# A change to a kernel

A Trainium2 kernel in raw Bass. Each change is traced through the code before it is run; then its result is given, and at the end why.

## The inputs

From the reference program:

~~~python
D_MODEL = 2048
BATCH = 1
SEQ = 256
DEPTH = 2
DEC_BATCH = 8
DEC_SEQ = 8
PAST_LEN = 2048
PAGE_SIZE = 128
N_A_LAYERS = DEPTH // 2
N_B_LAYERS = DEPTH - N_A_LAYERS
HEAD_SIZE_A = 64
N_HEADS_A = D_MODEL // HEAD_SIZE_A
D_DECAY_LORA = max(32, int(round(1.8 * math.sqrt(D_MODEL) / 32)) * 32)
D_AAA_LORA = max(32, int(round(1.8 * math.sqrt(D_MODEL) / 32)) * 32)
HEAD_DIM_B = 128
N_HEADS_B = D_MODEL // HEAD_DIM_B
Q_BLOCK = 128
RMS_EPS = 1e-6
LNX_EPS = 64e-5
kernel_name = "rwkv7_yoco_stickbreaking_step"
_drawn_inputs = setup_inputs
def setup_inputs(seed: int = 0) -> dict:
    key = jax.random.key(seed)
    ks = jax.random.split(key, 32)
    f32 = jnp.float32
    D = D_MODEL
    nrm = lambda i, shape: jax.random.normal(ks[i], shape, f32)
    n_pages = PAST_LEN // PAGE_SIZE
    n_used = DEC_BATCH * n_pages
    n_pool = n_used + max(1, n_used // 4)
    page_table = jax.random.permutation(ks[6], n_pool)[:n_used].reshape(DEC_BATCH, n_pages).astype(jnp.int32)
    return {
        "x_prompt": nrm(0, (BATCH, SEQ, D)),
        "x_sample": nrm(1, (DEC_BATCH, DEC_SEQ, D)),
        "state_shift": nrm(2, (N_A_LAYERS, DEC_BATCH, D)),
        "state_wkv": 0.1 * nrm(3, (N_A_LAYERS, DEC_BATCH, N_HEADS_A, HEAD_SIZE_A, HEAD_SIZE_A)),
        "cache_k": nrm(4, (n_pool, PAGE_SIZE, N_HEADS_B, HEAD_DIM_B)),
        "cache_v": nrm(5, (n_pool, PAGE_SIZE, N_HEADS_B, HEAD_DIM_B)),
        "page_table": page_table,
        "a_norm": 1.0 + 0.02 * nrm(7, (N_A_LAYERS, D)),
        "a_mu": jax.random.uniform(ks[8], (N_A_LAYERS, 6, D), f32),
        "a_w_rkvg": nrm(9, (N_A_LAYERS, 4, D, D)) * D ** -0.5,
        "a_w0": jax.random.uniform(ks[10], (N_A_LAYERS, D), f32, minval=-3.0, maxval=1.0),
        "a_w1": nrm(11, (N_A_LAYERS, D, D_DECAY_LORA)) * D ** -0.5,
        "a_w2": nrm(12, (N_A_LAYERS, D_DECAY_LORA, D)) * 0.1 * D_DECAY_LORA ** -0.5,
        "a_a0": 0.1 * nrm(13, (N_A_LAYERS, D)),
        "a_a1": nrm(14, (N_A_LAYERS, D, D_AAA_LORA)) * D ** -0.5,
        "a_a2": nrm(15, (N_A_LAYERS, D_AAA_LORA, D)) * 0.1 * D_AAA_LORA ** -0.5,
        "a_k_k": 0.85 + 0.05 * nrm(16, (N_A_LAYERS, D)),
        "a_k_a": 1.0 + 0.05 * nrm(17, (N_A_LAYERS, D)),
        "a_r_k": 0.1 * nrm(18, (N_A_LAYERS, N_HEADS_A, HEAD_SIZE_A)),
        "a_lnx_g": 1.0 + 0.02 * nrm(19, (N_A_LAYERS, D)),
        "a_lnx_b": 0.02 * nrm(20, (N_A_LAYERS, D)),
        "a_w_o": nrm(21, (N_A_LAYERS, D, D)) * D ** -0.5,
        "kv_norm": 1.0 + 0.02 * nrm(22, (D,)),
        "w_kv": nrm(23, (D, 2 * D)) * D ** -0.5,
        "b_norm": 1.0 + 0.02 * nrm(24, (N_B_LAYERS, D)),
        "b_w_qg": nrm(25, (N_B_LAYERS, D, 2 * D)) * D ** -0.5,
        "b_logit_bias": jax.random.uniform(ks[28], (N_B_LAYERS, N_HEADS_B), f32, minval=-10.0, maxval=-4.0),
        "b_w_o": nrm(26, (N_B_LAYERS, D, D)) * D ** -0.5,
        "final_norm": 1.0 + 0.02 * nrm(27, (D,)),
    }
def setup_inputs(seed=0):
    import zlib
    import numpy as np
    out = dict(_drawn_inputs(seed))
    spreads = {}
    factors = {'a_w1': 5.793,
     'a_w2': 5.987,
     'a_k_k': 3.556,
     'a_lnx_g': 6.903,
     'a_lnx_b': 6.741,
     'kv_norm': 2.827,
     'b_norm': 8.0,
     'final_norm': 2.828}
    for name, (base, spread) in spreads.items():
        noise = np.random.default_rng([zlib.crc32(name.encode()), seed]).standard_normal(out[name].shape)
        drawn = base * np.exp(spread * noise) if base else spread * noise
        out[name] = __import__('jax').numpy.asarray(drawn.astype(out[name].dtype))
    for name, factor in factors.items():
        out[name] = (out[name] * factor).astype(out[name].dtype)
    return out
~~~

## The kernel

This version passes the check below. Parts that the changes do not touch are left out, as marked.

~~~python
import math
from contextlib import ExitStack
import concourse.bass as bass
from concourse import mybir
F32 = mybir.dt.float32
F32R = mybir.dt.float32r
I32 = mybir.dt.int32
ALU = mybir.AluOpType
ACT = mybir.ActivationFunctionType
P = 128
D = 2048
NM = D // P
SEQ, NB, TS = 256, 8, 8
TOK = SEQ + NB * TS
LORA = 96
# ... lines 16 to 22 left out
VECS = ["a_norm", "kv_norm", "b_norm", "final_norm", "mu0", "mu1", "mu2", "mu3", "mu4", "mu5",
        "w0", "a0", "k_k", "k_a", "r_k", "lnx_g", "lnx_b"]
VEC = {n: i for i, n in enumerate(VECS)}
# ... lines 26 to 36 left out
def weight_buffers(nc, ctx, c_):
    def sb(name, shape):
        return ctx.enter_context(nc.sbuf_tensor(c_.name(name), shape, F32))
    c_.wraw = sb("wraw", [P, 4, QC, GW])
    c_.stage = sb("stage", [P, 4, TOK])
    c_.sig = sb("sig", [P, 4, TOK])
    c_.xtmp = sb("xtmp", [P, 2, 4, TOK])
    c_.xsq = c_.xtmp[:, 0]
    c_.rs = sb("rs", [P, TOK])
def x_buffers(nc, ctx, c_):
    c_.xhi = ctx.enter_context(nc.sbuf_tensor(c_.name("xhi"), [P, NM, TOK], F32R))
    c_.xlo = ctx.enter_context(nc.sbuf_tensor(c_.name("xlo"), [P, NM, TOK], F32R))
# ... lines 49 to 56 left out
def store_group(c_, sp, n, grp, g_all, spilled):
    sp.wait_ge(c_.evacuated, 4 * g_all + 4 + LEAD)
    dst = c_.spill[SP_I[PROJ[n]]].rearrange("m p t -> p m t")[:, bass.ds(4 * grp, 4), :]
    sp.dma_start(dst, c_.stage[:]).then_inc(c_.stored, 16)
# ... lines 61 to 101 left out
def act_split(c_, act, g_all, q):
# ... lines 103 to 111 left out
    act.activation(c_.whi[:, q % 2], c_.wraw[:, q], ACT.Copy).then_inc(c_.whi_ready, 1)
def dve_split(c_, dve, g_all, q):
    dve.wait_ge(c_.whi_ready, 4 * g_all + q + 1)
    dve.tensor_tensor(c_.wlo[:, q % 2], c_.wraw[:, q], c_.whi[:, q % 2],
                      ALU.subtract).then_inc(c_.wlo_ready, 1)
def act_gate(c_, act, n, g_all):
    if n is None or PROJ[n] not in GATED:
        return
    for m in range(4):
        act.wait_ge(c_.bank_full, 4 * g_all + m + 1)
        act.wait_ge(c_.evacuated, 4 * g_all + m - 3 + LEAD)
        act.activation(c_.sig[:, m], c_.psP[:, m, 0:TOK], ACT.Sigmoid).then_inc(c_.sig_ready, 1)
def dve_evacuate(c_, dve, n, g_all, grp):
# ... lines 125 to 127 left out
    for m in range(4):
# ... lines 129 to 137 left out
        if name in GATED:
            before = 16 * sum(PROJ[i] in GATED for i in range(n))
            dve.wait_ge(c_.sig_ready, before + 4 * grp + m + 1)
            dve.tensor_tensor(c_.stage[:, m], ps, c_.sig[:, m], ALU.mult).then_inc(c_.evacuated, 1)
        else:
            dve.tensor_copy(c_.stage[:, m], ps).then_inc(c_.evacuated, 1)
def act_x_quarter(c_, act, j, q):
    act.wait_ge(c_.xtmp_ready, 4 * (j + 1))
    act.activation(c_.xhi[:, 4 * q:4 * q + 4], c_.xtmp[:, j % 2], ACT.Copy).then_inc(c_.xhi_ready, 1)
# ... lines 147 to 151 left out
def dve_x_low(c_, dve, j, q):
    dve.wait_ge(c_.xhi_ready, j + 1)
    dve.tensor_tensor(c_.xlo[:, 4 * q:4 * q + 4], c_.xtmp[:, j % 2], c_.xhi[:, 4 * q:4 * q + 4],
                      ALU.subtract).then_inc(c_.x_ready, 1)
def dve_x_quarter(c_, dve, j, q, source):
    dve_x_tmp(c_, dve, j, q, source)
    dve_x_low(c_, dve, j, q)
def act_projection(c_, act, n, prev, roll=None, rolled=None, first=None):
# ... lines 160 to 174 left out
    group(g0, prev, g0 - 1, before_1=last_quarter if rolled is not None else None,
          first=first)
    with act.Fori(1, 3) as grp:
        group(grp + g0, n, grp + g0 - 1)
    def roll_quarter(q):
        wait_chunk_used(c_, act, g0 + 3, q)
        act_x_quarter(c_, act, roll + q, q)
    group(g0 + 3, n, g0 + 2, after=roll_quarter if roll is not None else None)
def dve_projection(c_, dve, n, prev, roll=None, rolled=None, source=None, source_now=None, first=None):
    g0 = 4 * n
    for q in range(4):
        if first is not None:
            dve_x_quarter(c_, dve, first + q, q, source_now)
        dve_split(c_, dve, g0, q)
        if q == 0:
            dve_evacuate(c_, dve, prev, g0 - 1, 3)
            if rolled is not None:
                dve_x_quarter(c_, dve, rolled + 3, 3, source_now)
# ... lines 193 to 197 left out
    for q in range(4):
        dve_split(c_, dve, g0 + 3, q)
        if q == 0:
            dve_evacuate(c_, dve, n, g0 + 2, 2)
        if roll is not None and q >= 1:
# ... lines 203 to 209 stand in the diff
    for m in range(NM):
        pe.wait_ge(c_.sq_ready, NM * j + m + 1)
        pe.matmul(c_.psN[:, 0:TOK], c_.ones[:], c_.xsq[:, m % 2], start=(m == 0),
                  stop=(m == NM - 1)).then_inc(c_.sq_summed, 1)
def norm_rsqrt_act(c_, act, j):
# ... lines 215 to 221 stand in the diff
        v = VEC[gain] * NM + m
        return dve.scalar_tensor_tensor(out=out, in0=c_.resT[:, m], scalar=c_.vec[:, v:v + 1],
                                        in1=c_.rs[:], op0=ALU.mult, op1=ALU.mult)
    return source
def mixed(c_, p):
    def source(dve, out, m):
        v = VEC[f"mu{p}"] * NM + m
        return dve.scalar_tensor_tensor(out=out, in0=c_.delta[:, m], scalar=c_.vec[:, v:v + 1],
                                        in1=c_.hT[:, m], op0=ALU.mult, op1=ALU.add)
    return source
def opening(nc, c_, a):
    with ExitStack() as ctx:
        def sb(name, shape, dt=F32):
# ... lines 235 to 290 stand in the diff
                               base=0, pattern=[[-1, P]], channel_multiplier=1).then_inc(ident_made, 1)
        @block.vector
        def _(dve):
            dve.memset(c_.ones[:], 1.0).then_inc(const_made, 1)
# ... lines 295 to 391 stand in the diff
                    k = NM * j + m
                    last = pe.matmul(psL[0:LORA, j, 0:TOK], w1[:, j, m], c_.xtmp[:, (k // 4) % 2, k % 4],
                                     start=(m == 0), stop=(m == NM - 1))
                    last.then_inc(mix_used, 1)
            for j in range(2):
                pe.wait_ge(low_ready, j + 1)
                for m in range(NM):
# ... lines 399 to 405 stand in the diff
    c_.wlo = ctx.enter_context(nc.sbuf_tensor(c_.name("wlo"), [P, 2, QC, GW], F32R))
    c_.psP = ctx.enter_context(nc.psum_tensor(c_.name("psP"), [P, 4, 512], F32))
def mixing_projections(nc, c_, a):
    with ExitStack() as ctx:
# ... lines 410 to 412 left out
        def _(pool):
            make_masks(c_, pool)
        @block.sync
        def _(sp):
# ... lines 417 to 421 left out
        def _(pe):
            for n in range(4):
                pe_projection(c_, pe, n, 4 * n)
        @block.scalar
# ... lines 426 to 432 stand in the diff
            dve.sem_inc(c_.evacuated, LEAD)
            dve.sem_inc(c_.stored, 1)
# ... lines 435 to 441 stand in the diff
        self.sem, self.names, self.n, self.seen = sem, {x: i for i, x in enumerate(names)}, len(names), 0
    def wait(self, eng, name, it):
# ... lines 444 to 448 left out
HS = 64
# ... lines 450 to 454 left out
v.Bz t.abT v.D v.F t.akT v.AK t.Dt a.Dt g.ID g.BpP g.BpS t.Vn a.Vn t.D2 a.D2 t.rbT v.RB t.D2t
# ... lines 456 to 471 left out
    while any(place is not None for place, _ in ahead):
# ... lines 473 to 486 left out
class Lane:
    def __init__(self, nc, ctx, k):
        self.k = k
        def sb(name, shape):
            return ctx.enter_context(nc.sbuf_tensor(f"rw{k}_{name}", shape, F32))
        def sem(name):
            return ctx.enter_context(nc.semaphore(f"rw{k}_{name}"))
        self.ins = {x: sb("in_" + x, [P, TOK]) for x in ("r", "k", "v", "s", "a", "g")}
        T = self.T = {x: sb(x, [P, TOK]) for x in
                      ("cs", "csm", "Pc", "Pi", "Pm", "kk0", "sq", "rn", "kk", "Az", "Bz", "Kz", "Rz",
                       "k2", "rk", "Bp", "Kp", "D", "F", "Dt", "AK", "RB", "RK", "Vn", "Bn", "Kn",
                       "D2", "D2t", "D4t", "W1", "Y", "Yt", "Et")}
# ... lines 499 to 516 left out
def mask_buffers(nc, ctx, c_):
    def sb(name, shape):
        return ctx.enter_context(nc.sbuf_tensor("rw_" + name, shape, F32))
    c_.masks = ctx.enter_context(nc.semaphore("rw_masks"))
    c_.blk, c_.blkm, c_.I2 = sb("blk", [P, P]), sb("blkm", [P, P]), sb("I2", [P, HS])
    c_.mS, c_.mI, c_.mD, c_.mF, c_.keep = (sb(x, [P, TOK]) for x in ("mS", "mI", "mD", "mF", "keep"))
    c_.mB, c_.mJ = sb("mB", [P, NB, HS]), sb("mJ", [P, NB])
# ... lines 524 to 574 left out
    c_.n_masks = n[0]
# ... lines 576 to 583 left out
def recurrence(nc, c_, a):
    with ExitStack() as ctx:
        def sem(name):
            return ctx.enter_context(nc.semaphore("rw_" + name))
# ... lines 588 to 603 left out
        def _(sp):
# ... lines 605 to 607 left out
            def load_early(l, i, prior):
# ... lines 609 to 619 left out
                src = a["state_wkv"][0].rearrange("b (m h) v k -> m (h v) b k", h=2)
# ... lines 621 to 652 left out
        def _(pool):
            pool.wait_ge(masks, c_.n_masks)
            def prepare(l, i):
# ... lines 656 to 666 left out
                v.wait(pool, "D", i)
# ... lines 668 to 690 left out
            def run(l, i):
                mj = mJ[:].unsqueeze(2).to_broadcast([P, NB, HS])
                for name, out, src in (("Bx", l.Bx, "Bn"), ("Kx", l.Kx, "Kn")):
                    yield AT["g." + name]
                    l.a.wait(pool, src, i)
# ... lines 696 to 699 left out
        def _(act):
# ... lines 701 to 760 left out
        def _(dve):
# ... lines 762 to 887 left out
        def _(pe):
# ... lines 889 to 965 left out
            def run(l, i):
                T, ST, SA = l.T, l.ST, l.SA
                for name in [x[2:] for x in RUN if x[0] == "t"]:
# ... lines 969 to 998 left out
                    else:
# ... lines 1000 to 1006 left out
                        elif step == "SA":
                            need(l.v, f"U{c}", i)
                            heads(l, name, i, [(at(T["X"], c), l.U[:], 0, HS)])
                        elif step == "S":
                            need(l.v, f"SA{c}", i)
                            heads(l, name, i, [(at(T["Bn"], c), new[:], 0, HS),
                                               (at(T["Kn"], c), at(T["Vn"], c), 0, HS)])
# ... lines 1014 to 1017 left out
def middle(nc, c_, a):
    with ExitStack() as ctx:
        split_buffers(nc, ctx, c_)
        c_.psN = ctx.enter_context(nc.psum_tensor(c_.name("psN"), [P, 512], F32))
# ... lines 1022 to 1025 left out
        def _(sp):
            load_group(c_, sp, wo, 0, None)
            for n in (wo, kk, kv, q, g2):
                sp_projection(c_, sp, n, n + 1 if n < g2 else None, first_store=(n == wo))
                if n == kk:
                    sp.dma_start(c_.res_spill.rearrange("m p t -> p m t"), c_.resT[:]).then_inc(res_stored, 16)
            store_group(c_, sp, g2, 3, 4 * g2 + 3, None)
            sp.wait_ge(res_stored, 16)
            sp.wait_ge(c_.stored, 16 * 32 + 1)
# ... lines 1035 to 1041 stand in the diff
            pe_projection(c_, pe, g2, 20)
        @block.scalar
# ... lines 1044 to 1051 stand in the diff
            act_projection(c_, act, q, kv, rolled=20)
            act_projection(c_, act, g2, q)
            act_gate(c_, act, g2, 4 * g2 + 3)
        @block.vector
        def _(dve):
            dve_projection(c_, dve, wo, None)
            dve_evacuate(c_, dve, wo, 4 * wo + 3, 3)
            dve.wait_ge(c_.rs_ready, 2)
            dve_projection(c_, dve, kk, None, source_now=normed(c_, "kv_norm"), first=16)
            dve_projection(c_, dve, kv, kk, roll=20, source=normed(c_, "b_norm"))
            dve_projection(c_, dve, q, kv, rolled=20, source_now=normed(c_, "b_norm"))
# ... lines 1063 to 1066 left out
ZW = P + SEQ
# ... lines 1068 to 1070 left out
def prompt_attention(nc, c_, a):
    with ExitStack() as ctx:
        def sb(name, shape, dt=F32):
            return ctx.enter_context(nc.sbuf_tensor("pa_" + name, shape, dt))
        def sem(name):
            return ctx.enter_context(nc.semaphore("pa_" + name))
# ... lines 1077 to 1094 left out
        def _(sp):
            sp.dma_start(bcol[:], a["b_logit_bias"][0].rearrange("(h o) -> h o", o=1)).then_inc(b_in, 16)
# ... lines 1097 to 1106 left out
            def store(i):
                for x, buf, mark in (("k", kn, "kn"), ("v", vn, "vn")):
                    s.wait(sp, mark, i)
                    sp.sem_inc(passed, 1)
                    for tt in range(2):
                        dst = a[f"o_{x}_p"][0, tt * P:(tt + 1) * P]
                        sp.dma_start(dst[:, bass.ds(HG * i, HG), :], buf[:, :, tt]).then_inc(kv_stored, 16)
                    dst = a[f"o_{x}_s"].rearrange("b t h d -> (b t) h d")
                    sp.dma_start(dst[:, bass.ds(HG * i, HG), :], buf[0:NB * TS, :, 2]).then_inc(kv_stored, 16)
# ... lines 1116 to 1123 left out
        def _(pool):
# ... lines 1125 to 1149 left out
        def _(act):
# ... lines 1151 to 1174 left out
        def _(dve):
            dve.wait_ge(b_in, 16)
            dve.tensor_scalar(bdiag[:], c_.ident[0:NHB, 0:NHB], bcol[:, 0:1], None, ALU.mult).then_inc(bias_made, 1)
# ... lines 1178 to 1207 left out
        def _(pe):
# ... lines 1209 to 1213 left out
            def rows(name, src, i):
# ... lines 1215 to 1220 left out
            with pe.Fori(0, NHB // HG) as i:
# ... lines 1222 to 1238 left out
                for h in range(HG):
                    pe.matmul(psB[:, h, 0:P], vn[:, h, 0], attT[:, h, 0:P], start=True, stop=True)
                    pe.matmul(psB[:, h, P:SEQ], vn[:, h, 0], attT[:, h, P:2 * P], start=True, stop=False)
                    last = pe.matmul(psB[:, h, P:SEQ], vn[:, h, 1], attT[:, h, 2 * P:ZW], start=False, stop=True)
                t.done(last, "o")
def closing(nc, c_, a):
    with ExitStack() as ctx:
        weight_buffers(nc, ctx, c_)
        split_buffers(nc, ctx, c_)
        yn = ctx.enter_context(nc.sbuf_tensor("yn", [P, 3, D], F32))
        c_.psN = ctx.enter_context(nc.psum_tensor(c_.name("psN"), [P, 512], F32))
        psT = ctx.enter_context(nc.psum_tensor("out_ps", [P, 3, 512], F32))
# ... lines 1251 to 1256 left out
        def _(sp):
            load_group(c_, sp, bo, 0, None)
            sp.wait_ge(c_.x_ready, 28)
            sp.dma_start(c_.resT[:], c_.res_spill.rearrange("m p t -> p m t")).then_inc(res_in, 16)
            sp_projection(c_, sp, bo, None, first_store=True)
            sp.wait_ge(out_ready, NM)
            for tt in range(2):
                sp.dma_start(a["o_y_p"][0, tt * P:(tt + 1) * P], yn[:, tt]).then_inc(y_stored, 16)
            sp.dma_start(a["o_y_s"].rearrange("b t d -> (b t) d"), yn[0:NB * TS, 2]).then_inc(y_stored, 16)
            sp.wait_ge(y_stored, 48)
# ... lines 1267 to 1273 stand in the diff
                    pe.wait_ge(out_ready, m - 2)
                for tt in range(3):
                    n = P if tt < 2 else NB * TS
                    last = pe.transpose(psT[0:n, m % 3, tt * P:(tt + 1) * P], c_.yT[:, m, tt * P:tt * P + n],
                                        c_.ident[:])
                last.then_inc(turned, 1)
        @block.scalar
        def _(act):
            for q in range(4):
# ... lines 1283 to 1290 stand in the diff
                               psT[:, m % 3, 0:2 * P].rearrange("p (t c) -> p t c", t=2), ACT.Copy)
                act.activation(yn[0:64, 2, m * P:(m + 1) * P], psT[0:64, m % 3, 2 * P:3 * P],
                               ACT.Copy).then_inc(out_ready, 1)
        @block.vector
        def _(dve):
            for q in range(4):
                dve.wait_ge(c_.xhi_ready, 24 + q + 1)
                dve.tensor_tensor(c_.xlo[:, 4 * q:4 * q + 4], c_.yT[:, 4 * q:4 * q + 4],
                                  c_.xhi[:, 4 * q:4 * q + 4], ALU.subtract).then_inc(c_.x_ready, 1)
# ... lines 1300 to 1302 left out
            dve.wait_ge(c_.rs_ready, 3)
            src = normed(c_, "final_norm")
            for m in range(NM):
                src(dve, c_.yT[:, m], m).then_inc(y_ready, 1)
# ... lines 1307 to 1311 left out
def sample_attention(nc, c_, a):
    with ExitStack() as ctx:
        def sb(name, shape, dt=F32):
            return ctx.enter_context(nc.sbuf_tensor("sa_" + name, shape, dt))
        def sem(name):
            return ctx.enter_context(nc.semaphore("sa_" + name))
# ... lines 1318 to 1331 left out
        psT = ctx.enter_context(nc.psum_tensor("sa_psT", [P, 512], F32))
        psM = ctx.enter_context(nc.psum_tensor("sa_psM", [P, 512], F32))
        ps_new, ps_turn, ps_fin = psM[:, 0:NEW], psM[0:NEW, 64:192], psM[:, 192:320]
        k_in, v_in = [sem(f"k_in{q}") for q in range(2)], [sem(f"v_in{q}") for q in range(2)]
# ... lines 1336 to 1338 left out
        abs_ready, exp_ready, ln_ready, sp_ready = (sem(x) for x in ("abs", "exp", "ln", "sp"))
# ... lines 1340 to 1352 left out
        def _(sp):
            sp.dma_start(pt[:], a["page_table"].rearrange("(o b) n -> o (b n)", o=1)).then_inc(pt_in, 16)
            sp.dma_start(vnew[:], a["o_v_s"].rearrange("b t h d -> (b t) (h d)")).then_inc(vn_in, 16)
# ... lines 1356 to 1358 left out
            def load_keys(k):
                if k >= 2:
                    sp.wait_ge(scored, k - 1)
                for pg in range(KB):
                    src = a["cache_k"][bass.ds(page(k, pg), 1), :, :, :].rearrange("o d h s -> (o d) h s")
                    sp.dma_start(kraw[:, k % 2, pg], src).then_inc(k_in[k % 2], 16)
            def load_values(k):
                if k >= 2:
                    sp.wait_ge(valued, k - 1)
                for pg in range(KB):
                    src = a["cache_v"][bass.ds(page(k, pg), 1), :, :, :].rearrange("o s h d -> (o s) (h d)")
                    sp.dma_start(vraw[:, k % 2, pg], src).then_inc(v_in[k % 2], 16)
# ... lines 1371 to 1376 left out
        def _(pool):
# ... lines 1378 to 1406 left out
        def _(act):
            act.preload_act_table_set("natural_log_exp_and_others")
            def magnitude(u):
                z_, w_, _ = buffers(u)
# ... lines 1411 to 1421 left out
                act.activation(w_, w_, ACT.Exp, scale=-1.0).then_inc(exp_ready, 1)
                act.wait_ge(exp_ready, u + 1)
                act.activation(w_, w_, ACT.Ln, bias=c_.ones[:, 0:1]).then_inc(ln_ready, 1)
            def weights(u):
                z_, w_, _ = buffers(u)
                act.wait_ge(arg_ready, u + 1)
                act.activation(w_, z_, ACT.Exp).then_inc(att_ready, 1)
            def turned(k):
                if k % NBLK == 0:
# ... lines 1431 to 1434 left out
                    act.activation(st_n[:], ps_turn, ACT.Copy).then_inc(stn_ready, 1)
# ... lines 1436 to 1438 left out
                act.activation(st[:, k % 2].rearrange("p t r -> p (t r)"), psT[:], ACT.Copy).then_inc(st_ready, 1)
            def output(b):
# ... lines 1441 to 1443 left out
                act.activation(osb[:, 2:4], psO[:, 2:4], ACT.Copy).then_inc(o_copied, 1)
# ... lines 1445 to 1458 left out
        def _(dve):
# ... lines 1460 to 1474 left out
            def rest(u):
                z_, w_, rc_ = buffers(u)
                n = NEW if u % 5 == 0 else BK
                dve.wait_ge(ln_ready, u + 1)
# ... lines 1479 to 1483 left out
                dve.tensor_tensor_scan(out=rc_[:, n - 1::-1], data0=onesz[:, 0:n], data1=w_[:, n - 1::-1],
                                       initial=0.0 if u % 5 == 0 else buffers(u - 1)[2][:, 0:1],
                                       op0=ALU.mult, op1=ALU.add).then_inc(rc_ready, 1)
                dve.wait_ge(rc_ready, u + 1)
                dve.tensor_tensor(z_, z_, rc_, ALU.subtract).then_inc(arg_ready, 1)
# ... lines 1489 to 1493 left out
            def gated(b):
                dve.wait_ge(final_summed, b + 1)
                dve.tensor_tensor(c_.yT[:, :, SEQ + TS * b:SEQ + TS * b + TS],
                                  ps_fin.rearrange("p (h q) -> p h q", h=NHB),
                                  c_.gS[:, :, TS * b:TS * b + TS], ALU.mult).then_inc(final_out, 1)
# ... lines 1499 to 1513 left out
        def _(pe):
# ... lines 1515 to 1540 left out
            def turn(k):
                u = unit(k)
                if k % NBLK == 0:
                    b = k // NBLK
                    pe.wait_ge(att_ready, u)
                    pe.transpose(ps_turn, w_n[:], c_.ident[:]).then_inc(new_turned, 1)
# ... lines 1547 to 1552 left out
            def values(k):
                b = k // NBLK
                pe.wait_ge(v_in[k % 2], 64 * (k // 2 + 1))
# ... lines 1556 to 1592 left out
def program(nc, a):
    c_ = Core()
    with ExitStack() as ctx:
        def sb(name, shape, dt=F32):
            return ctx.enter_context(nc.sbuf_tensor(name, shape, dt))
        def sem(name):
            return ctx.enter_context(nc.semaphore(name))
        used = set()
        def name(x):
            while x in used:
                x += "_"
            used.add(x)
            return x
        c_.name = name
        c_.W = {"r": a["a_w_rkvg"][0, 0], "k": a["a_w_rkvg"][0, 1], "v": a["a_w_rkvg"][0, 2],
                "g": a["a_w_rkvg"][0, 3], "wo": a["a_w_o"][0], "kk": a["w_kv"][:, 0:D],
                "kv": a["w_kv"][:, D:2 * D], "q": a["b_w_qg"][0][:, 0:D],
                "g2": a["b_w_qg"][0][:, D:2 * D], "bo": a["b_w_o"][0]}
        c_.spill = nc.dram_tensor("spill", [len(SPILL), NM, P, TOK], F32, kind="Internal").ap()
        c_.res_spill = nc.dram_tensor("res_spill", [NM, P, TOK], F32, kind="Internal").ap()
# ... lines 1613 to 1619 stand in the diff
        c_.evacuated = sem("evacuated")
        c_.stored = sem("stored")
        c_.bank_full = sem("bank_full")
        c_.chunk_used = sem("chunk_used")
        c_.sig_ready = sem("sig_ready")
        c_.xtmp_ready = sem("xtmp_ready")
        c_.xhi_ready = sem("xhi_ready")
        c_.x_ready = sem("x_ready")
        c_.sq_ready = sem("sq_ready")
        c_.sq_summed = sem("sq_summed")
        c_.ln_ready = sem("ln_ready")
        c_.rs_ready = sem("rs_ready")
        c_.w_in = [sem(f"w_in{q}") for q in range(4)]
        with ExitStack() as cm:
            mask_buffers(nc, cm, c_)
            with ExitStack() as ch:
# ... lines 1636 to 1643 stand in the diff
                recurrence(nc, c_, a)
                weight_buffers(nc, cx, c_)
                middle(nc, c_, a)
        c_.yT = c_.resT
        with ExitStack() as ca:
# ... lines 1649 to 1651 left out
            c_.biasQ = ca.enter_context(nc.sbuf_tensor("biasQ", [P, 1], F32))
            prompt_attention(nc, c_, a)
# ... lines 1654 to 1686 stand in the diff
~~~

## The check

Each version is built for the chip and then run in the instruction-level simulator with its race detector on. The run must end, and the outputs must be finite and agree with the reference within bounds. A version can fail by a data race, a semaphore race, a deadlock, NaN or inf, wrong values, a read of memory that it has not written, or a refusal by the build. The simulator fills memory that was never written with NaN and refuses most reads of bytes that still belong to an earlier tile.

## Change 1, to the kernel above

~~~diff
--- before.py
+++ after.py
@@ -203,7 +203,7 @@
             dve_x_quarter(c_, dve, roll + q - 1, q - 1, source)
 def norm_squares_act(c_, act, j):
     for m in range(NM):
-        if m >= 2:
+        if NM * j + m >= 2:
             act.wait_ge(c_.sq_summed, NM * j + m - 1)
         act.activation(c_.xsq[:, m % 2], c_.resT[:, m], ACT.Square).then_inc(c_.sq_ready, 1)
 def norm_sum_pe(c_, pe, j):
@@ -215,7 +215,7 @@
     act.wait_ge(c_.sq_summed, NM * (j + 1))
     act.activation(c_.rs[:], c_.psN[:, 0:TOK], ACT.Ln, bias=c_.consts[:, 0:1],
                    scale=1.0 / D).then_inc(c_.ln_ready, 1)
-    act.wait_ge(c_.ln_ready, j + 1)
+    act.wait_ge(c_.ln_ready, j + 2)
     act.activation(c_.rs[:], c_.rs[:], ACT.Exp, scale=-0.5).then_inc(c_.rs_ready, 1)
 def normed(c_, gain):
     def source(dve, out, m):
@@ -235,56 +235,51 @@
             return ctx.enter_context(nc.sbuf_tensor(name, shape, dt))
         def sem(name):
             return ctx.enter_context(nc.semaphore(name))
-        xnat = sb("xnat", [P, 3, D])
-        shnat = sb("shnat", [NB, D])
-        vnat = sb("vnat", [P, 3, P])
         shT = sb("shT", [P, NM, NB])
-        lastT = sb("lastT", [P, NB + 1, NM])
-        lastN = sb("lastN", [P, 2, P])
+        lastT = sb("lastT", [P, NM, NB + 1])
         w1 = sb("w1s", [P, 2, NM, LORA])
         w2 = sb("w2s", [LORA, 2, D])
         low = sb("low", [LORA, 2, TOK])
-        psT = ctx.enter_context(nc.psum_tensor("psT", [P, 4, 512], F32))
-        psN = c_.psN = ctx.enter_context(nc.psum_tensor(c_.name("psN"), [P, 512], F32))
+        psU = ctx.enter_context(nc.psum_tensor("psU", [P, 4, 512], F32))
+        psN = ctx.enter_context(nc.psum_tensor(c_.name("psN"), [P, 512], F32))
         psL = ctx.enter_context(nc.psum_tensor("psL", [P, 2, 512], F32))
-        psV = ctx.enter_context(nc.psum_tensor("psV", [P, 512], F32))
-        x_in, v_in, sh_in, lora_in = sem("x_in"), sem("v_in"), sem("sh_in"), sem("lora_in")
+        x_in, vec_in, sh_in, lora_in = [sem(f"x_in{q}") for q in range(4)], sem("vec_in"), sem("sh_in"), sem("lora_in")
         ident_made, const_made = sem("ident_made"), sem("const_made")
-        vec_turned, x_turned, sh_turned = sem("vec_turned"), sem("x_turned"), sem("sh_turned")
-        x_out, vec_ready, sh_ready = sem("x_out"), sem("vec_ready"), sem("sh_ready")
-        h_ready, delta_ready = sem("h_ready"), sem("delta_ready")
+        squared, sq_total, gained = sem("squared"), sem("sq_total"), sem("gained")
+        h_ready, delta_p, delta_s, delta_0 = sem("h_ready"), sem("delta_p"), sem("delta_s"), sem("delta_0")
         low_ready, up_summed, up_out = sem("low_ready"), sem("up_summed"), sem("up_out")
-        last_ready, last_turned, last_out, last_stored = (sem("last_ready"), sem("last_turned"),
-                                                          sem("last_out"), sem("last_stored"))
+        last_ready, last_stored = sem("last_ready"), sem("last_stored")
         mix_ready, mix_used, up_stored = sem("mix_ready"), sem("mix_used"), sem("up_stored")
+        h, dl = c_.hT, c_.delta
+        xsq = [c_.sig, c_.stage]
         block = ctx.enter_context(nc.Block())
+        def quarter(x, q):
+            return x[:, 4 * q:4 * q + 4]
         @block.sync
         def _(sp):
-            for n, name in enumerate(VECS):
-                src = a[name].rearrange("(m p) -> m p", p=P)
-                sp.dma_start(vnat[16 * (n % 8):16 * (n % 8) + 16, n // 8], src).then_inc(v_in, 16)
-            for t in range(2):
-                sp.dma_start(xnat[:, t], a["x_prompt"][0, t * P:(t + 1) * P]).then_inc(x_in, 16)
-            sp.dma_start(xnat[0:64, 2], a["x_sample"].rearrange("b t d -> (b t) d")).then_inc(x_in, 16)
-            sp.dma_start(shnat[:], a["state_shift"][0]).then_inc(sh_in, 16)
-            for j, (d1, d2) in enumerate((("a_w1", "a_w2"), ("a_a1", "a_a2"))):
-                sp.dma_start(w1[:, j], a[d1][0].rearrange("(m p) n -> p m n", p=P)).then_inc(lora_in, 16)
-                sp.dma_start(w2[:, j], a[d2][0]).then_inc(lora_in, 16)
+            for q in range(4):
+                sp.dma_start(quarter(c_.resT, q), a["xT"][:, 4 * q:4 * q + 4]).then_inc(x_in[q], 16)
+            sp.dma_start(c_.vec[:], a["vecs"]).then_inc(vec_in, 16)
+            sp.dma_start(shT[:], a["shT"]).then_inc(sh_in, 16)
+            sp.dma_start(w1[:], a["lora_w1"]).then_inc(lora_in, 16)
+            sp.dma_start(w2[:], a["lora_w2"]).then_inc(lora_in, 16)
             load_group(c_, sp, 0, 0, None)
-            sp.wait_ge(last_out, 2)
-            sp.dma_start(a["o_shift_s"][0].rearrange("b (m p) -> (b m) p", p=P),
-                         lastN[:, 0]).then_inc(last_stored, 16)
-            sp.dma_start(a["o_shift_p"][0, 0].rearrange("(m p) -> m p", p=P),
-                         lastN[0:NM, 1]).then_inc(last_stored, 16)
+            sp.wait_ge(last_ready, 2)
+            sp.dma_start(a["o_shift"], lastT[:]).then_inc(last_stored, 16)
             for j, name in enumerate(("s", "a")):
                 for g in range(4):
                     sp.wait_ge(up_out, 16 * j + 4 * g + 4)
+                    buf = (c_.stage, c_.sig)[g % 2]
                     sp.dma_start(c_.spill[SP_I[name]].rearrange("m p t -> p m t")[:, 4 * g:4 * g + 4],
-                                 c_.stage[:]).then_inc(up_stored, 16)
+                                 buf[:]).then_inc(up_stored, 16)
             sp.wait_ge(up_stored, 16 * 8)
-            sp.wait_ge(last_stored, 32)
+            sp.wait_ge(last_stored, 16)
         @block.gpsimd
         def _(pool):
+            for q in range(4):
+                pool.wait_ge(h_ready, q + 1)
+                pool.tensor_tensor(quarter(dl, q)[:, :, 1:SEQ], quarter(h, q)[:, :, 0:SEQ - 1],
+                                   quarter(h, q)[:, :, 1:SEQ], ALU.subtract).then_inc(delta_p, 1)
             pool.memset(c_.ident[:], 0.0).then_inc(ident_made, 1)
             pool.wait_ge(ident_made, 1)
             pool.affine_select(out=c_.ident[:], in_=c_.ident[:], compare_op=ALU.not_equal, fill=1.0,
@@ -295,97 +290,88 @@
             dve.memset(c_.consts[:, 0:1], RMS_EPS).then_inc(const_made, 1)
             dve.memset(c_.consts[:, 1:2], LNX_EPS).then_inc(const_made, 1)
             dve.memset(c_.consts[:, 2:3], 10.0 * math.log(2.0)).then_inc(const_made, 1)
-            dve.wait_ge(vec_turned, 3)
-            dve.tensor_copy(c_.vec[:, 0:NM * len(VECS)], psV[:, 0:NM * len(VECS)]).then_inc(vec_ready, 1)
-            dve.wait_ge(sh_turned, 1)
-            dve.tensor_copy(shT[:], psV[:, 384:512].rearrange("p (m b) -> p m b", m=NM)).then_inc(sh_ready, 1)
-            dve.wait_ge(vec_ready, 1)
             dve.wait_ge(c_.rs_ready, 1)
-            src = normed(c_, "a_norm")
-            for m in range(NM):
-                src(dve, c_.hT[:, m], m).then_inc(h_ready, 1)
-            dve.wait_ge(h_ready, NM)
-            dve.wait_ge(sh_ready, 1)
-            h, dl = c_.hT, c_.delta
-            dve.tensor_tensor(dl[:, :, 1:SEQ], h[:, :, 0:SEQ - 1], h[:, :, 1:SEQ],
-                              ALU.subtract).then_inc(delta_ready, 1)
-            dve.tensor_scalar(dl[:, :, 0:1], h[:, :, 0:1], -1.0, None, ALU.mult).then_inc(delta_ready, 1)
-            for b in range(NB):
-                t0 = SEQ + b * TS
-                dve.tensor_tensor(dl[:, :, t0 + 1:t0 + TS], h[:, :, t0:t0 + TS - 1],
-                                  h[:, :, t0 + 1:t0 + TS], ALU.subtract).then_inc(delta_ready, 1)
-                dve.tensor_tensor(dl[:, :, t0:t0 + 1], shT[:, :, b:b + 1], h[:, :, t0:t0 + 1],
-                                  ALU.subtract).then_inc(delta_ready, 1)
-                dve.tensor_copy(lastT[:, b], h[:, :, t0 + TS - 1]).then_inc(last_ready, 1)
-            dve.tensor_copy(lastT[:, NB], h[:, :, SEQ - 1]).then_inc(last_ready, 1)
-            dve.wait_ge(last_turned, 1)
-            dve.tensor_copy(lastN[:, 0], psN[:, 384:512]).then_inc(last_out, 1)
-            dve.wait_ge(last_turned, 2)
-            dve.tensor_copy(lastN[0:NM, 1], psN[0:NM, 384:512]).then_inc(last_out, 1)
-            dve.wait_ge(delta_ready, 2 + 2 * NB)
+            for q in range(4):
+                dve.wait_ge(gained, 4 * q + 4)
+                dve.tensor_tensor(quarter(h, q), quarter(h, q), c_.rs[:].unsqueeze(1).to_broadcast([P, 4, TOK]),
+                                  ALU.mult).then_inc(h_ready, 1)
+            def tokens(x, q):
+                return quarter(x, q)[:, :, SEQ:TOK].rearrange("p m (b u) -> p m b u", u=TS)
+            dve.wait_ge(sh_in, 16)
+            for q in range(4):
+                dve.wait_ge(h_ready, q + 1)
+                for i in range(4 * q, 4 * q + 4):
+                    ht = h[:, i, SEQ:TOK].rearrange("p (b u) -> p b u", u=TS)
+                    dt = dl[:, i, SEQ:TOK].rearrange("p (b u) -> p b u", u=TS)
+                    dve.tensor_tensor(dt[:, :, 1:TS], ht[:, :, 0:TS - 1], ht[:, :, 1:TS],
+                                      ALU.subtract).then_inc(delta_s, 1)
+                dve.tensor_tensor(tokens(dl, q)[:, :, :, 0], quarter(shT, q), tokens(h, q)[:, :, :, 0],
+                                  ALU.subtract).then_inc(delta_s, 1)
+            dve.wait_ge(delta_0, 1)
             for j in range(2):
                 source = mixed(c_, 4 + j)
                 for m in range(NM):
                     k = NM * j + m
                     if k >= 8:
                         dve.wait_ge(mix_used, k - 7)
+                    if j == 0 and m % 4 == 0:
+                        dve.wait_ge(delta_p, m // 4 + 1)
+                        dve.wait_ge(delta_s, 5 * (m // 4) + 5)
                     source(dve, c_.xtmp[:, (k // 4) % 2, k % 4], m).then_inc(mix_ready, 1)
+            for q in range(4):
+                if q < 2:
+                    dve.wait_ge(mix_used, 28 + 4 * q)
+                dve_x_quarter(c_, dve, q, q, mixed(c_, 0))
         @block.scalar
         def _(act):
             act.preload_act_table_set("natural_log_exp_and_others")
+            for q in range(4):
+                act.wait_ge(x_in[q], 16)
+                if q >= 2:
+                    act.wait_ge(sq_total, 4 * q - 4)
+                act.activation(xsq[q % 2][:], quarter(c_.resT, q), ACT.Square).then_inc(squared, 1)
+            act.wait_ge(vec_in, 16)
             for m in range(NM):
-                act.wait_ge(x_turned, m + 1)
-                act.activation(c_.resT[:, m], psT[:, m % 4, 0:TOK], ACT.Copy).then_inc(x_out, 1)
-            act.wait_ge(x_out, NM)
-            norm_squares_act(c_, act, 0)
-            act.wait_ge(const_made, 4)
-            norm_rsqrt_act(c_, act, 0)
+                if m == 8:
+                    act.wait_ge(const_made, 4)
+                    act.wait_ge(sq_total, NM)
+                    act.activation(c_.rs[:], psN[:, 0:TOK], ACT.Ln, bias=c_.consts[:, 0:1],
+                                   scale=1.0 / D).then_inc(c_.ln_ready, 1)
+                    act.wait_ge(c_.ln_ready, 1)
+                    act.activation(c_.rs[:], c_.rs[:], ACT.Exp, scale=-0.5).then_inc(c_.rs_ready, 1)
+                v = VEC["a_norm"] * NM + m
+                act.activation(h[:, m], c_.resT[:, m], ACT.Copy, scale=c_.vec[:, v:v + 1]).then_inc(gained, 1)
+            act.wait_ge(h_ready, 4)
+            act.activation(dl[:, :, 0:1], h[:, :, 0:1], ACT.Copy, scale=-1.0).then_inc(delta_0, 1)
+            act.activation(lastT[:, :, NB:NB + 1], h[:, :, SEQ - 1:SEQ], ACT.Copy).then_inc(last_ready, 1)
+            act.activation(lastT[:, :, 0:NB], h[:, :, SEQ + TS - 1:TOK:TS], ACT.Copy).then_inc(last_ready, 1)
             act.preload_act_table(ACT.Sigmoid)
             for j in range(2):
                 act.wait_ge(mix_used, NM * (j + 1))
                 act.activation(low[:, j], psL[0:LORA, j, 0:TOK],
                                ACT.Tanh if j == 0 else ACT.Copy).then_inc(low_ready, 1)
-            act.wait_ge(vec_ready, 1)
             for j in range(2):
                 for m in range(NM):
                     k = NM * j + m
                     act.wait_ge(up_summed, k + 1)
-                    if k >= 4 and k % 4 == 0:
-                        act.wait_ge(up_stored, 16 * (k // 4))
+                    if k >= 8 and k % 4 == 0:
+                        act.wait_ge(up_stored, 16 * (k // 4 - 1))
                     v = VEC[("w0", "a0")[j]] * NM + m
-                    act.activation(c_.stage[:, m % 4], psT[:, m % 4, 0:TOK], ACT.Sigmoid,
+                    buf = (c_.stage, c_.sig)[(k // 4) % 2]
+                    act.activation(buf[:, m % 4], psU[:, m % 4, 0:TOK], ACT.Sigmoid,
                                    bias=c_.vec[:, v:v + 1]).then_inc(up_out, 1)
+                    if k in (7, 11, 15, 19):
+                        q = k // 4 - 1
+                        act_x_quarter(c_, act, q, q)
         @block.tensor
         def _(pe):
-            pe.wait_ge(ident_made, 2)
-            pe.wait_ge(v_in, 16 * len(VECS))
             pe.wait_ge(const_made, 4)
-            for t in range(3):
-                w = min(P, NM * len(VECS) - P * t)
-                pe.transpose(psV[:, P * t:P * t + w], vnat[0:w, t], c_.ident[0:w, 0:w]).then_inc(vec_turned, 1)
-            pe.wait_ge(sh_in, 16)
-            pe.wait_ge(vec_ready, 1)
             for m in range(NM):
-                last = pe.transpose(psV[:, 384 + NB * m:384 + NB * m + NB], shnat[:, m * P:(m + 1) * P],
-                                    c_.ident[0:NB, 0:NB])
-            last.then_inc(sh_turned, 1)
-            pe.wait_ge(x_in, 48)
-            for m in range(NM):
-                if m >= 4:
-                    pe.wait_ge(x_out, m - 3)
-                for t in range(3):
-                    w = (P, P, NB * TS)[t]
-                    last = pe.transpose(psT[:, m % 4, t * P:t * P + w], xnat[0:w, t, m * P:(m + 1) * P],
-                                        c_.ident[0:w, 0:w])
-                last.then_inc(x_turned, 1)
-            norm_sum_pe(c_, pe, 0)
-            pe.wait_ge(last_ready, NB + 1)
-            pe.wait_ge(c_.rs_ready, 1)
-            pe.transpose(psN[:, 384:512], lastT[:, 0:NB].rearrange("p b m -> p (b m)"),
-                         c_.ident[:]).then_inc(last_turned, 1)
-            pe.wait_ge(last_out, 1)
-            pe.transpose(psN[0:NM, 384:512], lastT[:, NB], c_.ident[:]).then_inc(last_turned, 1)
-            pe.wait_ge(lora_in, 64)
+                if m % 4 == 0:
+                    pe.wait_ge(squared, m // 4 + 1)
+                pe.matmul(psN[:, 0:TOK], c_.ones[:], xsq[(m // 4) % 2][:, m % 4], start=(m == 0),
+                          stop=(m == NM - 1)).then_inc(sq_total, 1)
+            pe.wait_ge(lora_in, 32)
             for j in range(2):
                 for m in range(NM):
                     pe.wait_ge(mix_ready, NM * j + m + 1)
@@ -399,7 +385,7 @@
                     k = NM * j + m
                     if k >= 4:
                         pe.wait_ge(up_out, k - 3)
-                    pe.matmul(psT[:, m % 4, 0:TOK], w2[:, j, m * P:(m + 1) * P], low[:, j],
+                    pe.matmul(psU[:, m % 4, 0:TOK], w2[:, j, m * P:(m + 1) * P], low[:, j],
                               start=True, stop=True).then_inc(up_summed, 1)
 def split_buffers(nc, ctx, c_):
     c_.whi = ctx.enter_context(nc.sbuf_tensor(c_.name("whi"), [P, 2, QC, GW], F32R))
@@ -426,7 +412,7 @@
         def _(act):
             for n in range(4):
                 act_projection(c_, act, n, n - 1 if n else None, roll=4 * n + 4 if n < 3 else None,
-                               rolled=4 * n if n else None, first=None if n else 0)
+                               rolled=4 * n if n else None)
             act_gate(c_, act, 3, 15)
         @block.vector
         def _(dve):
@@ -435,7 +421,7 @@
             for n in range(4):
                 dve_projection(c_, dve, n, n - 1 if n else None, roll=4 * n + 4 if n < 3 else None,
                                rolled=4 * n if n else None, source=mixed(c_, n + 1) if n < 3 else None,
-                               source_now=mixed(c_, n), first=None if n else 0)
+                               source_now=mixed(c_, n))
             dve_evacuate(c_, dve, 3, 15, 3)
 class Marks:
     def __init__(self, sem, names):
@@ -1035,7 +1021,7 @@
         @block.tensor
         def _(pe):
             pe_projection(c_, pe, wo, 12)
-            norm_sum_pe(c_, pe, 1)
+            norm_sum_pe(c_, pe, 0)
             pe_projection(c_, pe, kk, 16)
             pe_projection(c_, pe, kv, 16)
             pe_projection(c_, pe, q, 20)
@@ -1044,8 +1030,8 @@
         def _(act):
             act_projection(c_, act, wo, None)
             act.wait_ge(c_.evacuated, 4 * (4 * wo + 4) + LEAD)
-            norm_squares_act(c_, act, 1)
-            norm_rsqrt_act(c_, act, 1)
+            norm_squares_act(c_, act, 0)
+            norm_rsqrt_act(c_, act, 0)
             act.preload_act_table(ACT.Sigmoid)
             act_projection(c_, act, kk, None, first=16)
             act_projection(c_, act, kv, kk, roll=20)
@@ -1267,7 +1253,7 @@
         @block.tensor
         def _(pe):
             pe_projection(c_, pe, bo, 24)
-            norm_sum_pe(c_, pe, 2)
+            norm_sum_pe(c_, pe, 1)
             for m in range(NM):
                 pe.wait_ge(y_ready, m + 1)
                 if m >= 3:
@@ -1283,8 +1269,8 @@
                 act.activation(c_.xhi[:, 4 * q:4 * q + 4], c_.yT[:, 4 * q:4 * q + 4], ACT.Copy).then_inc(c_.xhi_ready, 1)
             act_projection(c_, act, bo, None)
             act.wait_ge(c_.evacuated, 4 * (4 * bo + 4) + LEAD)
-            norm_squares_act(c_, act, 2)
-            norm_rsqrt_act(c_, act, 2)
+            norm_squares_act(c_, act, 1)
+            norm_rsqrt_act(c_, act, 1)
             for m in range(NM):
                 act.wait_ge(turned, m + 1)
                 act.activation(yn[:, 0:2, m * P:(m + 1) * P],
@@ -1613,7 +1599,7 @@
         c_.ident = sb("ident", [P, P])
         c_.ones = sb("ones", [P, P])
         c_.consts = sb("consts", [P, 4])
-        c_.vec = sb("vec", [P, 3 * P])
+        c_.vec = sb("vec", [P, NM * len(VECS)])
         c_.resT = sb("resT", [P, NM, TOK])
         c_.wlo_ready = sem("wlo_ready")
         c_.whi_ready = sem("whi_ready")
@@ -1636,8 +1622,8 @@
                 weight_buffers(nc, ch, c_)
                 c_.hT = ch.enter_context(nc.sbuf_tensor("hT", [P, NM, TOK], F32))
                 c_.delta = ch.enter_context(nc.sbuf_tensor("delta", [P, NM, TOK], F32))
+                x_buffers(nc, ch, c_)
                 opening(nc, c_, a)
-                x_buffers(nc, ch, c_)
                 mixing_projections(nc, c_, a)
             with ExitStack() as cx:
                 x_buffers(nc, cx, c_)
@@ -1654,33 +1640,53 @@
             sample_attention(nc, c_, a)
         x_buffers(nc, ctx, c_)
         closing(nc, c_, a)
-OUTS = (("o_y_p", (1, SEQ, D)), ("o_y_s", (NB, TS, D)), ("o_shift_p", (1, 1, D)),
+OUTS = (("o_y_p", (1, SEQ, D)), ("o_y_s", (NB, TS, D)), ("o_shift", (P, NM, NB + 1)),
         ("o_wkv_p", (1, 1, D // HS, HS, HS)), ("o_k_p", (1, SEQ, NHB, DH)), ("o_v_p", (1, SEQ, NHB, DH)),
-        ("o_shift_s", (1, NB, D)), ("o_wkv_s", (1, NB, D // HS, HS, HS)),
+        ("o_wkv_s", (1, NB, D // HS, HS, HS)),
         ("o_k_s", (NB, TS, NHB, DH)), ("o_v_s", (NB, TS, NHB, DH)))
-def vector_views(a):
-    for i in range(6):
-        a[f"mu{i}"] = a["a_mu"][0, i]
+def channel_vectors(inputs):
+    rows = {f"mu{i}": inputs["a_mu"][0, i] for i in range(6)}
     for x in ("w0", "a0", "k_k", "k_a", "lnx_g", "lnx_b"):
-        a[x] = a["a_" + x][0]
+        rows[x] = inputs["a_" + x][0]
     for x in ("a_norm", "b_norm"):
-        a[x] = a[x][0]
-    a["r_k"] = a["a_r_k"][0].rearrange("h n -> (h n)")
+        rows[x] = inputs[x][0]
+    for x in ("kv_norm", "final_norm"):
+        rows[x] = inputs[x]
+    rows["r_k"] = inputs["a_r_k"][0].reshape(D)
+    return [rows[x].reshape(NM, P) for x in VECS]
+def channels_first(rows):
+    import numpy as np
+    return np.transpose(rows.reshape(len(rows), NM, P), (2, 1, 0))
+def laid_out(inputs):
+    import numpy as np
+    inputs = {name: np.asarray(value) for name, value in inputs.items()}
+    tokens = np.concatenate([inputs["x_prompt"][0], inputs["x_sample"].reshape(NB * TS, D)])
+    out = {
+        "xT": channels_first(tokens),
+        "shT": channels_first(inputs["state_shift"][0]),
+        "vecs": np.concatenate(channel_vectors(inputs)).T,
+        "lora_w1": np.stack([inputs[x][0].reshape(NM, P, LORA).transpose(1, 0, 2) for x in ("a_w1", "a_a1")], axis=1),
+        "lora_w2": np.stack([inputs[x][0] for x in ("a_w2", "a_a2")], axis=1),
+        "cache_k": np.transpose(inputs["cache_k"], (0, 3, 2, 1)),
+    }
+    for x in ("state_wkv", "cache_v", "page_table", "a_w_rkvg", "a_w_o", "w_kv", "b_w_qg", "b_logit_bias", "b_w_o"):
+        out[x] = inputs[x]
+    return out
 def kernel(**inputs):
     import numpy as np
     import concourse.bacc as bacc
     from concourse.bass_utils import run_bass_kernel_spmd
     nc = bacc.Bacc("TRN2", target_bir_lowering=False, num_devices=1)
     a, arrays = {}, {}
-    for name, value in inputs.items():
-        if name == "cache_k":
-            value = np.transpose(value, (0, 3, 2, 1))
+    for name, value in laid_out(inputs).items():
         arrays["in_" + name] = np.ascontiguousarray(value)
         a[name] = nc.dram_tensor("in_" + name, arrays["in_" + name].shape,
                                  mybir.dt.from_np(arrays["in_" + name].dtype), kind="ExternalInput").ap()
     for name, shape in OUTS:
         a[name] = nc.dram_tensor(name, shape, F32, kind="ExternalOutput").ap()
-    vector_views(a)
     program(nc, a)
     r = run_bass_kernel_spmd(nc, [arrays], core_ids=[0])
-    return tuple(r.results[0][name] for name, _ in OUTS)
+    o = {name: r.results[0][name] for name, _ in OUTS}
+    shift = np.transpose(o["o_shift"], (2, 1, 0)).reshape(NB + 1, D)
+    return (o["o_y_p"], o["o_y_s"], np.ascontiguousarray(shift[NB:].reshape(1, 1, D)), o["o_wkv_p"], o["o_k_p"],
+            o["o_v_p"], np.ascontiguousarray(shift[:NB].reshape(1, NB, D)), o["o_wkv_s"], o["o_k_s"], o["o_v_s"])
~~~

### Trace

1. Hunks in order.
 - `norm_squares_act`, `norm_rsqrt_act`: guard on `NM * j + m`, `ln_ready` target j+2.
 - `opening`: natural-layout staging and transposes go; inputs arrive channels-first in `resT`, `vec`, `shT`, `w1`, and `w2` arrives stacked. PSUM is psU (4 banks), psN (1), psL (2). Squares use `sig`/`stage`; deltas are split over GpSimd, DVE and ACT; up-projection results alternate `stage` and `sig`; the first x quarters are made here.
 - `mixing_projections`: `first` dropped. `middle`, `closing`: norm index lowered by one.
 - `program`: `vec` is 272 columns; `x_buffers` moves ahead of `opening`.
 - Host: `laid_out`, output `o_shift`.

2. Norm counters. Opening now increments `squared`/`sq_total`, so `sq_ready` and `sq_summed` start at 0 in `middle` with j=0: targets m+1 and m-1. Closing, j=1, m=0 waits `sq_summed` 15, and m=1 waits 16; both were reached in `middle`. `ln_ready` is 1 after opening, 2 in middle (target 0+2), 3 in closing (1+2). `rs_ready` runs 1, 2, 3, matching `dve.wait_ge(c_.rs_ready, 2)` and 3. The counts agree.

3. Host shapes. `xT`: [320,16,128] transposed to [128,16,320], as `resT`. `vecs`: 17 blocks of [16,128] make [272,128], transposed [128,272]; column VEC*16+m is the one that is read. `lora_w1` is [128,2,16,96] and `lora_w2` [96,2,2048]. `o_shift` is [128,16,9], transposed back to [9,2048]. The returned tuple keeps the order of the old OUTS.

4. Space. Does moving `x_buffers` (2 x 20480 = 40960 bytes) overflow opening? Opening's own buffers are shT 512, lastT 576, w1 12288, w2 16384, low 2560: 32320 bytes. The mixing phase holds the same outer buffers and whi plus wlo. The constants QC and GW are not printed; four chunks covering 16 blocks and groups of 4 blocks give QC=4, GW=512, so whi plus wlo take 2 x 16384 = 32768. Opening is thus 448 bytes below a phase that already fitted, and `vec` shrank. PSUM takes seven banks of eight.

5. Squares. q=0 goes to sig, q=1 to stage; q=2 waits `sq_total` 4, when PE has finished with sig; q=3 waits 8. PE waits `squared` m//4+1 and `const_made` 4 for `ones`. ACT takes Ln at m=8 after `sq_total` 16, which also frees both square buffers before the up-projection. Sound.

6. h and deltas. ACT writes `h[:, m]` with `gained`; it waited on `vec_in` first. DVE waits `gained` 4, 8, 12, 16 and `rs_ready`, and multiplies in place, incrementing `h_ready`. GpSimd waits `h_ready` q+1 and writes columns 1..255. DVE writes 256..319: per quarter four increments plus one, so `5 * (m // 4) + 5` is 5, 10, 15, 20. ACT writes column 0 after `h_ready` 4, and DVE waits `delta_0` 1. These columns are disjoint and every reader is covered. All operands are SBUF, so GpSimd is allowed. `lastT` takes tokens 263..319 step 8, eight values, stored after `last_ready` 2.

7. Mixes and x quarters. The first eight mixes fill unused `xtmp`; k=8 waits `mix_used` 1. After 32 mixes, slot 0 is reused at `mix_used` 28, slot 1 at 32. Can ACT and DVE lock? ACT at k=7 waits `xtmp_ready` 4, which needs only `mix_used` 28; PE passed 32 before `low_ready`. DVE then waits `xhi_ready` 1 from ACT at k=7. `dve_x_tmp` is left out, so its internal reuse wait is not visible. Quarters 0..3 leave `x_ready` at 4, replacing those formerly made with `first=0`; rolls still begin at 4. No cycle appears in the printed lines.

8. Who now waits for `ident`? The PE wait `ident_made, 2` went with the transposes; readers come in later blocks. Whether the block end orders that write is not printed, so nothing is concluded.

9. Input semaphores. Each `x_in[q]` carries one DMA; `lora_in` carries two and is awaited at the full 32; `vec_in` and `sh_in` carry one each. Every such wait needs all of its DMAs.

10. Up-projection stores. SP issues the store of group 0 from `stage` after `up_out` 4, then group 1 from `sig` after `up_out` 8, both with `.then_inc(up_stored, 16)` and no SP wait between. ACT, before k=8, runs `act.wait_ge(up_stored, 16 * (k // 4 - 1))`, that is 16, then overwrites `stage`. Can both stores be in flight at that wait? `up_out` becomes 8 when k=7 completes, which is exactly what lets SP issue store 1; ACT's next up-projection write is k=8. Between them ACT has `act_x_quarter(c_, act, 0, 0)` at k=7, which only waits on `xtmp_ready`, nothing about a store.

11. The old form had target `16 * (k // 4)`: at k=4 it was 16 with only one store issued, so every increment was needed. In the new form at k=8, 32 increments may be arriving and the wait asks for 16. The Trainium skill, on why a DMA increments by 16, states that two DMAs in flight sharing one semaphore can meet a wait for the first with the second's early engine completions, and asks for one semaphore per in-flight slot. It also says that completion is not FIFO per issuing engine. So the same SP queue does not close this.

12. Middle trip: k=12 waits 32 with stores 0, 1 and possibly 2 issued (`up_out` 12 is reached after k=11). Last trip: k=28 waits 96, with seven stores possibly issued. The pattern repeats at every reuse. The final `sp.wait_ge(up_stored, 16 * 8)` is a full count and sound, but too late for the reuse. The consequence of an early pass is ACT writing `stage` while store 0 still reads it.

13. Weighing: arithmetic and layout close on printed lines, space with the inferred QC and GW, and the other handshakes but for the unseen `dve_x_tmp`; `ident` remains unproved. The shared `up_stored` with alternating buffers is a wait that different increments can meet. The overwrite of `stage` is its consequence, so the semaphore is the cause and is met first. The forecast is a semaphore race at the k=8 wait, with some chance that the detector takes stores of one queue as ordered.

Verdict before the run: it fails with a semaphore race (chance of passing: 17 in 100).

### Result

The version failed with a semaphore race.

~~~text
SemaphoreRace: Activation (I-296) waits for semaphore $142 up_stored >= 16, which can be met by SP (I-67) (incremented it to 16) and also by SP (I-69) (incremented it to 32): on hardware the wait may pass after either.
~~~

## Trying a fix

Steps 10 and 11 found this: the Activation wait `up_stored >= 16` is the one at k=8, and SP's I-67 and I-69, reaching 16 and 32, are the stores of groups 0 and 1. The repair can count each buffer's stores apart, which keeps the alternation of `stage` and `sig`.

~~~diff
--- before.py
+++ after.py
@@ -250,5 +250,6 @@
         low_ready, up_summed, up_out = sem("low_ready"), sem("up_summed"), sem("up_out")
         last_ready, last_stored = sem("last_ready"), sem("last_stored")
-        mix_ready, mix_used, up_stored = sem("mix_ready"), sem("mix_used"), sem("up_stored")
+        mix_ready, mix_used = sem("mix_ready"), sem("mix_used")
+        up_stored = [sem(f"up_stored{q}") for q in range(2)]
         h, dl = c_.hT, c_.delta
         xsq = [c_.sig, c_.stage]
@@ -272,6 +273,7 @@
                     buf = (c_.stage, c_.sig)[g % 2]
                     sp.dma_start(c_.spill[SP_I[name]].rearrange("m p t -> p m t")[:, 4 * g:4 * g + 4],
-                                 buf[:]).then_inc(up_stored, 16)
-            sp.wait_ge(up_stored, 16 * 8)
+                                 buf[:]).then_inc(up_stored[g % 2], 16)
+            for q in range(2):
+                sp.wait_ge(up_stored[q], 16 * 4)
             sp.wait_ge(last_stored, 16)
         @block.gpsimd
@@ -356,5 +358,5 @@
                     act.wait_ge(up_summed, k + 1)
                     if k >= 8 and k % 4 == 0:
-                        act.wait_ge(up_stored, 16 * (k // 4 - 1))
+                        act.wait_ge(up_stored[(k // 4) % 2], 16 * (k // 8))
                     v = VEC[("w0", "a0")[j]] * NM + m
                     buf = (c_.stage, c_.sig)[(k // 4) % 2]
~~~

At k=8, 12, 16, 20, 24 and 28 the targets are 16, 16, 32, 32, 48 and 48, each the full count of stores issued from that buffer. Its next store needs `up_out` increments that come after the wait, so nothing else can meet it. Four stores per buffer make the final 64. One more semaphore is needed. The larger risk is a second fault in the new x quarters, whose `dve_x_tmp` is left out; it seems modest. Chance of passing: 80 in 100.

The patched version passed the check.

The run confirms that one semaphore per buffer removes the race and that nothing else in the new x quarters stops the check; the patched version was not run on a chip. The patch cures the fault and adds no order beyond the reuse it guards: `stage` and `sig` still alternate, and a store of one may run beside a store of the other. It gives up one more semaphore. The printed code shows no other place to mend.

## Why change 1 failed

The deciding rule is on the DMA page of the Trainium skill: up to 16 engines finish a DMA independently, so with two DMAs in flight on one semaphore the second's early engine completions can meet a wait for the first. Before the change one buffer protected these lines, as each reuse wait asked for the total issued.

A chip is exposed too: ACT could overwrite `stage` while part of store 0 still reads it, spoiling the spilled values (not run).

The trace in hindsight. The forecast was right, by the real cause: steps 10 and 11 decided it and hold. Step 10's "no SP wait between" is loose: SP does wait for `up_out` 8 there, but that wait does not need store 0 to have landed, so the conclusion stands.

Step 4 inferred QC=4 and GW=512 from constants that are not printed; step 7 left the unseen `dve_x_tmp` open, and step 8 the order of the `ident` write. The patched version passes with those parts unaltered, which settles for the checker that the buffers fit and that the other two are ordered, though not the two constants themselves. Step 13's doubt, that stores of one queue might count as ordered, is settled by the message for this wait: the increments of these two stores on `up_stored` do not.

To carry over. When a single staging buffer becomes two, recount how many DMAs can be outstanding on the completion semaphore at each reuse wait: a target below the issued total can be met by the other buffer's store unless that store's increments are ordered after the wait or after the increments that it counts. One semaphore per buffer lets both stores stay in flight; waiting for the total issued is also safe, but gives up that overlap.
